# A change to a kernel

A Trainium2 kernel in Tile for eight cores. Each change is traced through the code before it is run; then its result is given, and at the end why.

## The inputs

From the reference program:

~~~python
D_MODEL = 1024
BATCH = 1
SEQ = 256
DEPTH = 1
CHUNK = 64
NORM_EPS = 1e-5
SB_HEADS = 8
SB_HEAD_DIM = 64
SB_WIDTH = SB_HEADS * SB_HEAD_DIM
Q_BLOCK = 128
POOL_WINDOWS = (2, 4, 8, 16)
POOL_GROUPS = len(POOL_WINDOWS)
POOL_GROUP_DIM = 128
POOL_WIDTH = POOL_GROUPS * POOL_GROUP_DIM
MIX_WIDTH = SB_WIDTH + POOL_WIDTH
IN_PROJ_WIDTH = 3 * SB_WIDTH + POOL_WIDTH
N_EXPERTS = 32
TOP_K = 4
D_FF = D_MODEL
SWIGLU_LIMIT = 7.0
SWIGLU_ALPHA = 1.702
EXPERT_BLOCK = 256
kernel_name = "stickbreak_pool_hybrid_moe"
_drawn_inputs = setup_float32
def setup_float32(seed: int = 0) -> dict:
    key = jax.random.key(0)
    ks = jax.random.split(key, 17)
    f32 = jnp.float32
    nrm = lambda k, shape, s: jax.random.normal(k, shape, f32) * s
    L = DEPTH
    return {
        "x": jax.random.normal(ks[0], (BATCH, SEQ, D_MODEL), f32),
        "norm1_g": 1.0 + nrm(ks[1], (L, D_MODEL), 0.02),
        "w_in": nrm(ks[2], (L, D_MODEL, IN_PROJ_WIDTH), D_MODEL ** -0.5),
        "sb_norm_g": 1.0 + nrm(ks[3], (L, SB_WIDTH), 0.02),
        "w_pool": nrm(ks[4], (L, POOL_GROUPS, POOL_GROUP_DIM, POOL_GROUP_DIM), POOL_GROUP_DIM ** -0.5),
        "pool_scale": 1.0 + nrm(ks[5], (L, POOL_GROUPS, POOL_GROUP_DIM), 0.02),
        "w_out": nrm(ks[6], (L, MIX_WIDTH, D_MODEL), MIX_WIDTH ** -0.5),
        "norm2_g": 1.0 + nrm(ks[7], (L, D_MODEL), 0.02),
        "w_router": nrm(ks[8], (L, D_MODEL, N_EXPERTS), D_MODEL ** -0.5),
        "b_router": nrm(ks[9], (L, N_EXPERTS), 0.01),
        "w_gate_up": nrm(ks[10], (L, N_EXPERTS, D_MODEL, 2 * D_FF), D_MODEL ** -0.5),
        "b_gate_up": nrm(ks[11], (L, N_EXPERTS, 2 * D_FF), 0.02),
        "w_down": nrm(ks[12], (L, N_EXPERTS, D_FF, D_MODEL), D_FF ** -0.5),
        "b_down": nrm(ks[13], (L, N_EXPERTS, D_MODEL), 0.02),
        "final_norm_g": 1.0 + nrm(ks[14], (D_MODEL,), 0.02),
    }
def setup_float32(seed=0):
    import zlib
    import numpy as np
    out = dict(_drawn_inputs(seed))
    spreads = {}
    factors = {'b_router': 2.869, 'b_gate_up': 6.653, 'b_down': 7.547, 'final_norm_g': 2.869}
    for name, (base, spread) in spreads.items():
        noise = np.random.default_rng([zlib.crc32(name.encode()), seed]).standard_normal(out[name].shape)
        drawn = base * np.exp(spread * noise) if base else spread * noise
        out[name] = __import__('jax').numpy.asarray(drawn.astype(out[name].dtype))
    for name, factor in factors.items():
        out[name] = (out[name] * factor).astype(out[name].dtype)
    return out
def setup_inputs():
    return {k: jnp.asarray(v).astype(jnp.bfloat16) for k, v in setup_float32(0).items()}
~~~

## The kernel

This version passes the check below.

~~~python
import numpy as np
import concourse.bass as bass
from concourse import mybir
BF = mybir.dt.bfloat16
F32 = mybir.dt.float32
U32 = mybir.dt.uint32
I32 = mybir.dt.int32
A = mybir.AluOpType
ACTF = mybir.ActivationFunctionType
ALL = ("core_a", "core_b", "hbm")
P = 128
CAP = 64
EPS = 1e-5
SYNC = mybir.DependencyInfo(mybir.DependencyClass.Sync, mybir.DependencyReason.DATA)
def input_shard_spec():
    return {
        "w_gate_up": (None, ALL, None, None),
        "b_gate_up": (None, ALL, None),
        "w_down": (None, ALL, None, None),
        "b_down": (None, ALL, None),
    }
def kernel(tc, ins, outs):
    nc = tc.nc
    with nc.allow_non_contiguous_dma(reason="small strided loads"):
        _body(tc, nc, ins, outs[0])
def _body(tc, nc, ins, out):
    from contextlib import ExitStack
    wtab = nc.inline_tensor(
        np.array([[2.0 ** (c // 2 + 1)] for c in range(8)], dtype=np.float32), name="wtab"
    )
    PE_, ACT_, DVE_ = mybir.EngineType.PE, mybir.EngineType.Activation, mybir.EngineType.DVE
    with ExitStack() as es:
        pers = es.enter_context(tc.sbuf_pool(name="pers", bufs=1))
        wpool = es.enter_context(tc.sbuf_pool(name="wts", bufs=3))
        es.enter_context(tc.manual_schedule(engines={PE_, ACT_, DVE_}))
        og = pers.tile([P, 2176], BF, name="og")
        recv1 = og[:].rearrange("p (c n) -> p c n", c=2)
        og8 = og[:, 0:2048].rearrange("p (a n) -> p a n", a=8)
        allh = pers.tile([P, 8, 256], BF, name="allh")
        gk = pers.tile([P, 2, 4], F32, name="gk")
        rsg = pers.tile([P, 2, 1], F32, name="rsg")
        rv = [pers.tile([P, 2, 256], BF, name=f"rv{q}") for q in range(4)]
        cc = es.enter_context(
            tc.collective(
                replica_groups=[list(range(8))],
                shared_outs=[og[:], allh[:], gk[:], rsg[:]] + [r[:] for r in rv],
                sems=9,
            )
        )
        s_rs, s_h, s_g = cc.sems[0:3]
        s_f = cc.sems[3:5]
        s_q = cc.sems[5:9]
        fs = ExitStack()
        front = fs.enter_context(tc.sbuf_pool(name="front", bufs=1))
        ps = ExitStack()
        psF = ps.enter_context(tc.psum_pool(name="psF", bufs=1))
        x_sb = front.tile([P, 2, 1024], BF, name="x_sb", tag="x4")
        gv = front.tile([8, P], BF, name="gv")
        win = front.tile([P, 8, 320], BF, name="win")
        wwin = front.tile([P, 1], F32, name="wwin")
        wo = front.tile([P, 1024], BF, name="wo")
        wr = front.tile([P, 8, 32], BF, name="wr")
        g2p = front.tile([P, 8], BF, name="g2p")
        gsb16 = front.tile([P, 2], BF, name="gsb16")
        wpl = front.tile([P, 64], BF, name="wpl")
        xq = front.tile([32, 1024], BF, name="xq")
        br = front.tile([32, 32], BF, name="br")
        gf = pers.tile([P, 256], BF, name="gf")
        g4 = front.tile([4, 2, 256], BF, name="g4")
        sel4 = front.tile([4, 4, 32], BF, name="sel4")
        bgu = pers.tile([P, 2048], BF, name="bgu")
        bdn = pers.tile([P, 1024], BF, name="bdn")
        dmy = pers.tile([1, 2], F32, name="dmy")
        nc.vector.memset(dmy[:], 0.0)
        nc.scalar.activation(dmy[:, 1:2], dmy[:, 0:1], ACTF.Sigmoid)
        nhalf = pers.tile([P, 1], F32, name="nhalf")
        nc.vector.memset(nhalf[:], -0.5)
        d0i = front.tile([P, P], I32, name="d0i", tag="d0i")
        nc.gpsimd.iota(d0i[:], pattern=[[1, P]], base=0, channel_multiplier=-1)
        dts = front.tile([P, 2, 256], F32, name="dts", tag="aT")
        nc.gpsimd.iota(dts[:], pattern=[[-128, 2], [1, 256]], base=0, channel_multiplier=-1, allow_small_or_imprecise_dtypes=True)
        tp1 = front.tile([P, 256], F32, name="tp1", tag="keep")
        nc.gpsimd.iota(tp1[:], pattern=[[1, 256]], base=1, channel_multiplier=0, allow_small_or_imprecise_dtypes=True)
        iot = pers.tile([P, 64], F32, name="iot")
        nc.gpsimd.iota(iot[:], pattern=[[1, 64]], base=0, channel_multiplier=0, allow_small_or_imprecise_dtypes=True)
        nc.gpsimd.memset(sel4[:], 1.0)
        nc.gpsimd.affine_select(
            out=sel4[:], in_=sel4[:], pattern=[[-1, 4], [0, 32]], compare_op=A.is_equal, fill=0.0, base=0, channel_multiplier=1
        )
        nc.gpsimd.memset(bgu[:], 0.0)
        nc.gpsimd.memset(bdn[:], 0.0)
        wdmas = []
        def load(dst, src):
            return tc.keep_in_program_order(nc.sync.dma_start(out=dst, in_=src))
        def wload(dst, src, ahead=3):
            d = load(dst, src)
            if len(wdmas) >= ahead:
                tc.add_manual_dep(d.ins, wdmas[-ahead].ins.name, SYNC, reason="keep the DMA queue short")
            wdmas.append(d)
        xv = ins["x"][0].rearrange("(c p) d -> p c d", p=P)
        for c in range(2):
            load(x_sb[:, c], xv[:, c])
        load(gv[:], ins["norm1_g"][0].rearrange("(k p) -> k p", p=P))
        pid_a = nc.scalar.partition_id()
        wiv = ins["w_in"][0].rearrange("(k p) n -> p k n", p=P)
        for j in range(3):
            nc.scalar.dma_start(out=win[:, :, 64 * j : 64 * j + 64], in_=wiv[:, :, bass.ds(pid_a * 64 + 512 * j, 64)])
        nc.scalar.dma_start(out=win[:, :, 192:320], in_=wiv[:, :, bass.ds((pid_a // 2) * 128 + 1536, 128)])
        pid = nc.sync.partition_id()
        grp = pid // 2
        load(wwin[:], wtab[bass.ds(pid, 1), :].to_broadcast([P, 1]))
        def late_loads():
            load(wo[0:64], ins["w_out"][0, bass.ds(pid * 64, 64), :])
            yield
            load(wo[64:128], ins["w_out"][0, bass.ds(pid * 64 + 512, 64), :])
            load(g2p[:], ins["norm2_g"][0].rearrange("(p k) -> p k", p=P))
            load(wr[:], ins["w_router"][0].rearrange("(p k) e -> p k e", p=P))
            yield
            load(
                gsb16[0:64, 0:1],
                ins["sb_norm_g"][0, bass.ds(pid * 64, 64)].rearrange("(p o) -> p o", o=1),
            )
            load(
                gsb16[64:128, 1:2],
                ins["pool_scale"][0].rearrange("g d -> (g d)")[bass.ds(pid * 64, 64)].rearrange("(p o) -> p o", o=1),
            )
            yield
            load(
                wpl[:],
                ins["w_pool"][0].rearrange("g c d -> (g c) d")[bass.ds(grp * 128, 128), bass.ds((pid % 2) * 64, 64)],
            )
            yield
            for c in range(2):
                load(xq[c * 16 : c * 16 + 16], ins["x"][0, bass.ds(pid * 32, 32), :].rearrange("(t c) n -> c t n", c=2)[c])
            yield
            load(g4[:, 0], ins["norm2_g"][0].rearrange("(q n) -> q n", q=4))
            load(g4[:, 1], ins["final_norm_g"].rearrange("(q n) -> q n", q=4))
            yield
            load(br[:], ins["b_router"][0:1, :].to_broadcast([32, 32]))
            load(bgu[0:4], ins["b_gate_up"][0])
            load(bdn[0:4], ins["b_down"][0])
        more = late_loads()
        wg, wd = [], []
        for e in range(4):
            g = wpool.tile([P, 8, 2048], BF, name="wg")
            d = wpool.tile([P, 8, 1024], BF, name="wd")
            gsrc = ins["w_gate_up"][0, e].rearrange("(k p) n -> p k n", p=P)
            dsrc = ins["w_down"][0, e].rearrange("(k p) n -> p k n", p=P)
            for i in range(8):
                if e < 3:
                    wload(g[:, i], gsrc[:, i])
                else:
                    b, j, ks = i // 4, i // 2 % 2, slice(i % 2 * 4, i % 2 * 4 + 4)
                    o = slice(j * 1024 + b * 512, j * 1024 + b * 512 + 512)
                    wload(g[:, ks, o], gsrc[:, ks, o])
                if e + i > 0:
                    next(more, None)
            for q in (0, 2, 1, 3):
                for ks in [slice(0, 8)] if e < 3 or q < 3 else [slice(0, 4), slice(4, 6), slice(6, 8)]:
                    wload(d[:, ks, q * 256 : q * 256 + 256], dsrc[:, ks, q * 256 : q * 256 + 256], 3 if ks.start < 6 else 4)
                next(more, None)
            wg.append(g)
            wd.append(d)
        def rsqrt(dst, src, scale, sbuf=False):
            eng = nc.gpsimd if sbuf else nc.vector
            eng.tensor_scalar(dst, src, scale, EPS, A.mult, A.add)
            nc.gpsimd.tensor_tensor(dst, dst, nhalf[:].to_broadcast(list(dst.shape)), A.pow)
        warm = front.tile([P, 512], BF, name="warm", tag="mpool")
        nc.vector.memset(warm[:], 0.0)
        wm_ps = psF.tile([P, 512], F32, name="wm_ps", tag="b4")
        for i in range(7):
            nc.tensor.matmul(wm_ps[:], warm[:, 0:128], warm[:], start=True, stop=True)
        d0 = front.tile([P, P], F32, name="d0", tag="d0")
        nc.vector.tensor_copy(d0[:], d0i[:])
        ident = pers.tile([P, P], BF, name="ident")
        nc.vector.tensor_scalar(ident[:], d0[:], 0.0, None, A.is_equal)
        identf = pers.tile([P, P], F32, name="identf")
        nc.vector.tensor_scalar(identf[:], d0[:], 0.0, None, A.is_equal)
        inv = front.tile([P, 384], F32, name="inv", tag="inv")
        nc.vector.memset(inv[:, 128:256], 0.0)
        nc.vector.tensor_scalar(inv[:, 0:128], d0[:], 0.0, None, A.is_ge)
        nc.vector.tensor_scalar(inv[:, 256:384], d0[:], 0.0, None, A.is_ge)
        neg = front.tile([P, 384], BF, name="neg", tag="neg")
        nc.vector.tensor_scalar(neg[:], inv[:], -1e30, None, A.mult)
        gT_ps = psF.tile([P, 8], BF, name="gT_ps", tag="b7")
        nc.tensor.transpose(gT_ps[:], gv[:], ident[0:8, 0:8])
        gT = front.tile([P, 8], F32, name="gT")
        ss1 = front.tile([P, 2], F32, name="ss1")
        rs1 = front.tile([P, 2], F32, name="rs1")
        junk = front.tile([P, 1024], BF, name="junk", tag="mpool")
        junk2 = front.tile([P, 1024], BF, name="junk2", tag="qkT")
        nc.scalar.activation(junk[:], x_sb[:, 0], ACTF.Square, accum_out=ss1[:, 0:1])
        nc.vector.scalar_tensor_tensor(
            junk2[:], x_sb[:, 1], 1.0, x_sb[:, 1], A.mult, A.mult, accum_out=ss1[:, 1:2]
        )
        nc.vector.tensor_copy(gT[:], gT_ps[:])
        rsqrt(rs1[:], ss1[:], 1.0 / 1024, True)
        hi = front.tile([P, 8, 256], BF, name="hi", tag="hi")
        lo = front.tile([P, 8, 256], BF, name="lo", tag="lo")
        xT_ps = [psF.tile([P, 2, 256], BF, name=f"xT_ps{i}", tag=f"b{i}") for i in range(4)]
        korder = (0, 2, 4, 6, 1, 3, 5, 7)
        for k in korder:
            o = xT_ps[k // 2][:, k % 2]
            for c in range(2):
                nc.tensor.transpose(o[:, c * 128 : c * 128 + 128], x_sb[:, c, k * 128 : k * 128 + 128], ident[:])
            nc.scalar.activation(hi[:, k], o, ACTF.Copy, scale=gT[:, k : k + 1])
            nc.vector.scalar_tensor_tensor(lo[:, k], o, gT[:, k : k + 1], hi[:, k], A.mult, A.subtract)
        rr_ps = psF.tile([P, 256], F32, name="rr_ps", tag="b7")
        for c in range(2):
            nc.tensor.matmul(
                rr_ps[:, c * 128 : c * 128 + 128], rs1[:, c : c + 1].to_broadcast([P, P]), identf[:], start=True, stop=True
            )
        rr = front.tile([P, 256], F32, name="rr", tag="rr")
        nc.scalar.activation(rr[:], rr_ps[:], ACTF.Copy)
        icnt = front.tile([P, 256], F32, name="icnt", tag="qkT")
        nc.vector.tensor_scalar(icnt[:], tp1[:], wwin[:], None, A.min)
        nc.vector.reciprocal(icnt[:], icnt[:])
        mpool = front.tile([P, 2, 256], F32, name="mpool", tag="mpool")
        late = front.tile([P, 1024], F32, name="late", tag="lo")
        nc.vector.tensor_scalar(mpool[:], dts[:], wwin[:], None, A.is_lt)
        nc.vector.scalar_tensor_tensor(mpool[:], dts[:], 0.0, mpool[:], A.is_ge, A.mult)
        nc.vector.tensor_tensor(mpool[:], mpool[:], icnt[:].unsqueeze(1).to_broadcast([P, 2, 256]), A.mult)
        nc.vector.scalar_tensor_tensor(mpool[:], dts[:], 0.0, mpool[:], A.is_equal, A.subtract)
        qk_ps = psF.tile([P, 256], F32, name="qk_ps", tag="b4")
        vu_ps = [psF.tile([P, 192], F32, name=f"vu_ps{c}", tag=f"b{5 + c}") for c in range(2)]
        for n, k in enumerate(korder):
            for i, xt in enumerate((hi, lo)):
                nc.tensor.matmul(qk_ps[:], win[:, k, 0:128], xt[:, k], start=n + i == 0, stop=n + i == 8)
        for c in range(2):
            for n, k in enumerate(korder):
                for i, xt in enumerate((hi, lo)):
                    nc.tensor.matmul(
                        vu_ps[c][:], xt[:, k, c * 128 : c * 128 + 128], win[:, k, 128:320], start=n + i == 0, stop=n + i == 8
                    )
        woT_ps = psF.tile([P, 8, P], BF, name="woT_ps", tag="b2")
        qkT = front.tile([64, 2, 256], F32, name="qkT", tag="qkT")
        nc.vector.tensor_tensor(qkT[:, 0], qk_ps[0:64], rr[0:64], A.mult)
        nc.vector.tensor_tensor(qkT[:, 1], qk_ps[64:128], rr[64:128], A.mult)
        vu = front.tile([P, 2, 192], F32, name="vu")
        for c in range(2):
            nc.scalar.activation(vu[:, c], vu_ps[c][:], ACTF.Copy, scale=rs1[:, c : c + 1])
        z_ps = psF.tile([P, 384], F32, name="z_ps", tag="b0")
        nc.tensor.matmul(z_ps[:], ident[:], neg[:], start=True, stop=False)
        nc.tensor.matmul(z_ps[:, 0:128], qkT[:, 0, 0:128], qkT[:, 1, 0:128], start=False, stop=False)
        nc.tensor.matmul(z_ps[:, 128:384], qkT[:, 0, 128:256], qkT[:, 1, :], start=False, stop=True)
        for k in range(8):
            nc.tensor.transpose(woT_ps[:, k], wo[:].rearrange("m (p k) -> m k p", k=8)[:, k], ident[:])
        keep = front.tile([P, 384], F32, name="keep", tag="keep")
        beta = front.tile([P, 384], F32, name="beta", tag="beta")
        nc.scalar.activation(keep[:], z_ps[:], ACTF.Sigmoid, scale=-0.125)
        nc.scalar.activation(beta[:], z_ps[:], ACTF.Sigmoid, scale=0.125)
        pk = front.tile([P, 385], F32, name="pk", tag="hi")
        nc.gpsimd.memset(pk[:, 384:385], 1.0)
        nc.vector.tensor_tensor_scan(pk[:, 383::-1], keep[:, ::-1], inv[:, ::-1], 1.0, A.mult, A.max)
        nc.vector.tensor_tensor(beta[:], beta[:], pk[:, 1:385], A.mult)
        mp_ps = psF.tile([P, 256], F32, name="mp_ps", tag="b1")
        for sc in range(2):
            nc.tensor.matmul(mp_ps[:], vu[:, sc, 64:192], mpool[:, sc], start=sc == 0, stop=sc == 1)
        g2T = front.tile([P, 8], F32, name="g2T")
        nc.scalar.activation(g2T[:], g2p[:], ACTF.Copy)
        wrf = front.tile([P, 8, 32], F32, name="wrf", tag="qkT")
        wrh = front.tile([P, 2, 8, 32], BF, name="wrh", tag="rr")
        nc.gpsimd.tensor_tensor(wrf[:], wr[:], g2T[:].unsqueeze(2).to_broadcast([P, 8, 32]), A.mult)
        nc.gpsimd.tensor_copy(wrh[:, 0], wrf[:])
        nc.gpsimd.tensor_tensor(wrh[:, 1], wrf[:], wrh[:, 0], A.subtract)
        mp = late[:, 0:256]
        nc.scalar.activation(mp, mp_ps[:], ACTF.Copy, scale=-1.0)
        woT = front.tile([P, 8, P], BF, name="woT", tag="hi")
        nc.scalar.activation(woT[:], woT_ps[:], ACTF.Copy)
        gsc = front.tile([P, 2], F32, name="gsc")
        nc.vector.tensor_copy(gsc[0:64, 0:1], gsb16[0:64, 0:1])
        nc.vector.tensor_copy(gsc[64:128, 1:2], gsb16[64:128, 1:2])
        wplf = front.tile([P, 64], F32, name="wplf")
        nc.vector.tensor_copy(wplf[:], wpl[:])
        aT_ps = psF.tile([P, 384], F32, name="aT_ps", tag="b3")
        for i in range(3):
            nc.tensor.transpose(aT_ps[:, i * 128 : i * 128 + 128], beta[:, i * 128 : i * 128 + 128], identf[:])
        aT = front.tile([P, 384], F32, name="aT", tag="aT")
        nc.vector.tensor_copy(aT[:], aT_ps[:])
        sb_ps = psF.tile([P, 2, 64], F32, name="sb_ps", tag="b4")
        nc.tensor.matmul(sb_ps[:, 0], aT[:, 0:128], vu[:, 0, 0:64], start=True, stop=True)
        nc.tensor.matmul(sb_ps[:, 1], aT[:, 128:256], vu[:, 0, 0:64], start=True, stop=False)
        nc.tensor.matmul(sb_ps[:, 1], aT[:, 256:384], vu[:, 1, 0:64], start=False, stop=True)
        ssb = front.tile([P, 2], F32, name="ssb")
        rsb = front.tile([P, 2], F32, name="rsb")
        jk2 = front.tile([P, 2, 64], F32, name="jk2", tag="d0")
        for c in range(2):
            nc.scalar.activation(jk2[:, c], sb_ps[:, c], ACTF.Square, accum_out=ssb[:, c : c + 1])
        rsqrt(rsb[:], ssb[:], 1.0 / 64, True)
        sbT_ps = psF.tile([64, 256], F32, name="sbT_ps", tag="b5")
        nc.tensor.matmul(sbT_ps[:], vu[:, 0, 0:64], aT[:, 0:256], start=True, stop=False)
        nc.tensor.matmul(sbT_ps[:, 128:256], vu[:, 1, 0:64], aT[:, 256:384], start=False, stop=True)
        pl_ps = psF.tile([P, 256], F32, name="pl_ps", tag="b1")
        nc.tensor.matmul(pl_ps[64:128], wplf[:], mp, start=True, stop=True)
        mixT = late[:, 256:512]
        sbg = late[0:64, 512:768]
        mixb = front.tile([P, 256], BF, name="mixb")
        nc.scalar.activation(sbg, sbT_ps[:], ACTF.Copy, scale=gsc[0:64, 0:1])
        nc.vector.tensor_scalar(mixT[64:128], pl_ps[64:128], gsc[64:128, 1:2], None, A.mult)
        nc.scalar.activation(mixb[64:128], mixT[64:128], ACTF.Copy)
        v_ps = psF.tile([P, 32], F32, name="v_ps", tag="b2")
        for k in range(8):
            for i in range(2):
                nc.tensor.matmul(v_ps[:], woT[:, k], wrh[:, i, k], start=k + i == 0, stop=k + i == 8)
        vr = front.tile([P, 32], F32, name="vr")
        nc.scalar.activation(vr[:], v_ps[:], ACTF.Copy)
        rb_ps = psF.tile([64, 256], F32, name="rb_ps", tag="b7")
        for c in range(2):
            nc.tensor.matmul(
                rb_ps[:, c * 128 : c * 128 + 128], rsb[:, c : c + 1].to_broadcast([P, 64]), identf[:], start=True, stop=True
            )
        nc.vector.tensor_tensor(mixb[0:64], sbg, rb_ps[:], A.mult)
        nc.vector.tensor_tensor(mixT[0:64], sbg, rb_ps[:], A.mult)
        part = front.tile([P, 2, 1088], BF, name="part", tag="x4")
        mv = mixb[:].rearrange("m (p c) -> m c p", c=2)
        mvf = mixT.rearrange("m (p c) -> m c p", c=2)
        pa_ps = []
        for c in range(2):
            for n in range(2):
                o = psF.tile([P, 512], F32, name="pa_ps", tag=("b0", "b2", "b3", "b5")[c * 2 + n])
                nc.tensor.matmul(o[:], mv[:, c], wo[:, n * 512 : n * 512 + 512], start=True, stop=True)
                pa_ps.append(o)
        pl2_ps = psF.tile([P, 2, 32], F32, name="pl2_ps", tag="b4")
        for c in range(2):
            nc.tensor.matmul(pl2_ps[:, c], mvf[:, c], vr[:], start=True, stop=True)
        for c in range(2):
            nc.vector.tensor_copy(part[:, c, 0:512], pa_ps[c * 2][:])
            nc.scalar.activation(part[:, c, 512:1024], pa_ps[c * 2 + 1][:], ACTF.Copy)
        nc.scalar.activation(part[:, :, 1024:1088].bitcast(F32), pl2_ps[:], ACTF.Copy)
        inc = cc.remote_dma_broadcast_einops(recv1.bitcast(F32), part[:].bitcast(F32), remote_sem=s_rs, rearrange="R (S t) c n -> S (R t) c n")
        onesb = pers.tile([P, P], BF, name="onesb")
        nc.gpsimd.memset(onesb[:], 1.0)
        lb = pers.tile([P, P], BF, name="lb")
        nc.vector.tensor_scalar(lb[:], d0i[:], 0.0, None, A.is_gt)
        tmod = front.tile([P, P], I32, name="tmod", tag="inv")
        nc.vector.tensor_scalar(tmod[:], d0i[:], 31, None, A.bitwise_and)
        t16 = front.tile([P, 16], I32, name="t16")
        nc.vector.tensor_scalar(t16[:], d0i[:, 0:16], 15, None, A.bitwise_and)
        bq = pers.tile([P, P], F32, name="bq")
        nc.vector.tensor_scalar(bq[:], tmod[:], 0.0, None, A.is_equal)
        self_ = front.tile([P, 2, 32], F32, name="self_")
        nc.vector.memset(self_[:], 0.0)
        for c in range(2):
            nc.vector.tensor_scalar(self_[:, c, c * 16 : c * 16 + 16], t16[:], 0.0, None, A.is_equal)
        sel = pers.tile([P, 2, 32], BF, name="sel")
        nc.vector.tensor_copy(sel[:], self_[:])
        oh = pers.tile([P, 4, 64], BF, name="oh")
        nc.gpsimd.memset(oh[:], 1.0)
        nc.gpsimd.affine_select(
            out=oh[:], in_=oh[:], pattern=[[-1, 4], [0, 64]], compare_op=A.is_equal, fill=0.0, base=0, channel_multiplier=1
        )
        xqT_ps = psF.tile([P, 8, 32], BF, name="xqT_ps", tag="b7")
        for k in range(8):
            nc.tensor.transpose(xqT_ps[:, k], xq[:].rearrange("t (p k) -> t k p", k=8)[:, k], ident[0:32, 0:32])
        xqT = late[:, 768:1024].bitcast(BF)[:, 0:256].rearrange("p (k n) -> p k n", k=8)
        nc.scalar.activation(xqT, xqT_ps[:], ACTF.Copy)
        g_ps = psF.tile([P, 2, 256], F32, name="g_ps", tag="b4")
        for i in range(2):
            nc.tensor.matmul(g_ps[:, i], sel4[:].rearrange("k q t -> k (q t)"), g4[:, i], start=True, stop=True)
        nc.scalar.activation(gf[:], g_ps[:, 1], ACTF.Copy)
        x2_ps = psF.tile([P, 256], F32, name="x2_ps", tag="b1")
        for q in range(4):
            nc.tensor.matmul(
                x2_ps[q * 32 : q * 32 + 32], ident[0:32, 0:32], xq[:, q * 256 : q * 256 + 256], start=True, stop=False, tile_position=(0, q * 32)
            )
        lg_ps = psF.tile([32, 32], F32, name="lg_ps", tag="b6")
        for k in range(8):
            for i in range(2):
                nc.tensor.matmul(lg_ps[:], xqT[:, k], wrh[:, i, k], start=k + i == 0, stop=False)
        cc.wait_inc(s_rs, inc, acquire=[og[:]])
        for q in range(4):
            for c in range(2):
                nc.tensor.matmul(
                    x2_ps[q * 32 : q * 32 + 32], sel[:, c], recv1[:, c, q * 256 : q * 256 + 256],
                    start=False, stop=c == 1, tile_position=(0, q * 32),
                )
        ss2 = front.tile([P, 1], F32, name="ss2")
        jk3 = front.tile([P, 256], BF, name="jk3", tag="mpool")
        nc.scalar.activation(jk3[:], x2_ps[:], ACTF.Square, accum_out=ss2[:])
        for c in range(2):
            nc.tensor.matmul(lg_ps[:], self_[:, c], recv1[:, c, 1024:1088].bitcast(F32), start=False, stop=c == 1)
        tot_ps = psF.tile([P, 1], F32, name="tot_ps", tag="b7")
        nc.tensor.matmul(tot_ps[:], bq[:], ss2[:], start=True, stop=True)
        rs2 = front.tile([P, 1], F32, name="rs2")
        brf = front.tile([32, 32], F32, name="brf")
        nc.vector.tensor_copy(brf[:], br[:])
        rsqrt(rs2[:], tot_ps[:], 1.0 / 1024)
        x2 = front.tile([P, 256], F32, name="x2", tag="aT")
        nc.vector.tensor_copy(x2[:], x2_ps[:])
        x2hl = pers.tile([P, 2, 256], BF, name="x2hl")
        h2 = front.tile([P, 256], BF, name="h2")
        nc.vector.scalar_tensor_tensor(h2[:], x2[:], rs2[:], g_ps[:, 0], A.mult, A.mult)
        inc = cc.remote_dma_broadcast_einops(
            allh[:], h2[:], remote_sem=s_h, repeat="R (a t) n -> S (R t) a n", sizes={"a": 8, "t": 16}
        )
        cc.wait_inc(s_h, inc, acquire=[allh[:]])
        nc.gpsimd.tensor_copy(x2hl[:, 0], x2[:])
        nc.gpsimd.tensor_tensor(x2hl[:, 1], x2[:], x2hl[:, 0], A.subtract)
        lg = front.tile([32, 32], F32, name="lg")
        nc.vector.scalar_tensor_tensor(lg[:], lg_ps[:], rs2[0:32], brf[:], A.mult, A.add)
        m8 = front.tile([32, 8], F32, name="m8")
        nc.vector.max(m8[:], lg[:])
        ix = front.tile([32, 8], U32, name="ix")
        nc.vector.max_index(ix[:], m8[:], lg[:])
        nm = front.tile([32, 1], F32, name="nm")
        nc.vector.tensor_scalar(nm[:], m8[:, 0:1], -1.0, None, A.mult)
        ex = front.tile([32, 4], F32, name="ex")
        en = front.tile([32, 4], F32, name="en")
        sm = front.tile([32, 1], F32, name="sm")
        nc.scalar.activation(en[:], m8[:, 0:4], ACTF.Sigmoid, bias=m8[:, 0:1], scale=-1.0)
        nc.scalar.activation(ex[:], m8[:, 0:4], ACTF.Sigmoid, bias=nm[:])
        ixf = front.tile([32, 8], F32, name="ixf")
        nc.vector.tensor_copy(ixf[:], ix[:])
        t3 = front.tile([32, 32, 4], F32, name="t3", tag="neg")
        nc.vector.tensor_tensor(
            t3[:], iot[0:32, 0:32].unsqueeze(2).to_broadcast([32, 32, 4]), ixf[:, 0:4].unsqueeze(1).to_broadcast([32, 32, 4]), A.is_equal
        )
        nc.vector.reciprocal(en[:], en[:])
        nc.vector.tensor_tensor(ex[:], ex[:], en[:], A.mult)
        nc.vector.tensor_reduce(sm[:], ex[:], axis=mybir.AxisListType.X, op=A.add)
        nc.vector.reciprocal(sm[:], sm[:])
        nc.vector.tensor_scalar(ex[:], ex[:], sm[:], None, A.mult)
        nc.vector.tensor_tensor(t3[:], t3[:], ex[:].unsqueeze(1).to_broadcast([32, 32, 4]), A.mult)
        gl = front.tile([32, 32], F32, name="gl")
        nc.vector.tensor_reduce(gl[:], t3[:], axis=mybir.AxisListType.X, op=A.add)
        inc = cc.remote_dma_broadcast_einops(
            gk[:], gl[:], remote_sem=s_g, rearrange="R (c t) (S e) -> S (R t) c e", sizes={"c": 2, "S": 8}
        )
        cc.wait_inc(s_g, inc, acquire=[gk[:]])
        ps.close()
        fs.close()
        moe = es.enter_context(tc.sbuf_pool(name="moe", bufs=1))
        ps = ExitStack()
        psC = ps.enter_context(tc.psum_pool(name="psC", bufs=1))
        mk = moe.tile([P, 2, 4], F32, name="mk")
        mkb = moe.tile([P, 2, 4], BF, name="mkb")
        nc.vector.tensor_scalar(mk[:], gk[:], 0.0, None, A.is_gt)
        nc.vector.tensor_copy(mkb[:], mk[:])
        pos_ps = psC.tile([P, 3, 4], F32, name="pos_ps")
        for c in range(2):
            nc.tensor.matmul(pos_ps[:, 2], onesb[:], mkb[:, c], start=c == 0, stop=c == 1)
        nc.tensor.matmul(pos_ps[:, 0], lb[:], mkb[:, 0], start=True, stop=True)
        nc.tensor.matmul(pos_ps[:, 1], lb[:], mkb[:, 1], start=True, stop=False)
        nc.tensor.matmul(pos_ps[:, 1], onesb[:], mkb[:, 0], start=False, stop=True)
        posm = moe.tile([P, 2, 4], F32, name="posm")
        nc.vector.scalar_tensor_tensor(posm[:], pos_ps[:, 0:2], 1.0, mk[:], A.add, A.mult)
        nc.vector.tensor_scalar(posm[:], posm[:], -1.0, None, A.add)
        eq = moe.tile([P, 2, 4, 64], BF, name="eq")
        for c in range(2):
            nc.vector.tensor_tensor(
                eq[:, c], iot[:].unsqueeze(1).to_broadcast([P, 4, 64]), posm[:, c].unsqueeze(2).to_broadcast([P, 4, 64]), A.is_equal
            )
        most = moe.tile([1, 1], F32, name="most")
        over = moe.tile([1, 1], I32, name="over")
        nc.vector.tensor_reduce(most[:], pos_ps[0:1, 2], axis=mybir.AxisListType.X, op=A.max)
        nc.vector.tensor_scalar(over[:], most[:], CAP + 0.5, None, A.is_gt)
        gb = moe.tile([P, 2, 4], BF, name="gb")
        nc.vector.tensor_copy(gb[:], gk[:])
        pg = moe.tile([P, 2, 4, 2, 64], BF, name="pg")
        for c in range(2):
            for dup in range(2):
                nc.gpsimd.tensor_tensor(
                    pg[:, c, :, dup], eq[:, c], gb[:, c].unsqueeze(2).to_broadcast([P, 4, 64]), A.mult
                )
        xg = moe.tile([P, 8, 256], BF, name="xg")
        for i in range(4):
            xg_ps = psC.tile([P, 2, 256], F32, name=f"xg_ps{i}")
            for hh in range(2):
                for c in range(2):
                    nc.tensor.matmul(
                        xg_ps[:, hh], allh[:, i * 2 + c, hh * 128 : hh * 128 + 128], eq[:, c].rearrange("p e s -> p (e s)"),
                        start=c == 0, stop=c == 1,
                    )
            if i % 2:
                nc.scalar.activation(xg[:, 2 * i : 2 * i + 2], xg_ps[:], ACTF.Copy)
            else:
                nc.vector.tensor_copy(xg[:, 2 * i : 2 * i + 2], xg_ps[:])
        ps.close()
        psD = es.enter_context(tc.psum_pool(name="psD", bufs=1))
        wk = es.enter_context(tc.sbuf_pool(name="wk", bufs=2))
        pgt = moe.tile([P, 4, 2, P], BF, name="pgt")
        cmb = [[psD.tile([P, 2, 2, 128], F32, name=f"cmb{i}{dh}") for dh in range(2)] for i in range(2)]
        def combine(e, q, ys):
            for c in range(2):
                for dh in range(2):
                    nc.tensor.matmul(
                        cmb[q // 2][dh][:, q % 2, c], pgt[dh * 64 : dh * 64 + 64, e, c], ys[dh * 64 : dh * 64 + 64],
                        start=e == 0 and c + q % 2 == 0, stop=e == 3, tile_position=(dh * 64, 0), skip_group_check=True,
                    )
        def gate_up(e, out, j, hh, o, n):
            a = j * 1024 + hh * 512 + o
            tp = (0, hh * 64)
            yield lambda: nc.tensor.matmul(out, oh[:, e], bgu[:, a : a + n], start=True, stop=False, tile_position=tp)
            for k in range(8):
                yield lambda: nc.tensor.matmul(
                    out, xg[:, k, e * 64 : e * 64 + 64], wg[e][:, k, a : a + n], start=False, stop=k == 7, tile_position=tp
                )
        def down(e, ht, out, qs, dh):
            tp = (0, dh * 64)
            wdv = wd[e][:].rearrange("p k (q h n) -> p k q h n", q=4, h=2)
            bdv = bdn[:].rearrange("p (q h n) -> p q h n", q=4, h=2)
            yield lambda: nc.tensor.matmul(out, oh[:, e], bdv[:, qs, dh], start=True, stop=False, tile_position=tp)
            for f in range(8):
                hh, j = (f // 4, f % 4) if e < 3 else (f // 2 % 2, f // 4 * 2 + f % 2)
                yield lambda: nc.tensor.matmul(
                    out, ht[:, j, hh * 64 : hh * 64 + 64], wdv[:, f, qs, dh], start=False, stop=f == 7, tile_position=tp
                )
        def together(*streams, at=None):
            for i, fns in enumerate(zip(*streams)):
                if at and i in at:
                    at[i]()
                for fn in fns:
                    fn()
        def keep_warm(out, n):
            for _ in range(n):
                nc.tensor.matmul(out, ident[:], warm2[:, 0 : out.shape[-1]], start=True, stop=True)
        warm2 = moe.tile([P, 256], BF, name="warm2")
        nc.gpsimd.memset(warm2[:], 0.0)
        hts = {}
        def transposed(e, ha, gs):
            if e not in hts:
                hts[e] = psD.tile([P, 4, P], BF, name="ht_ps"), wk.tile([P, 4, P], BF, name="ht")
            ht_ps, ht = hts[e]
            js = range(gs.start // 128, gs.stop // 128)
            for j in js:
                nc.tensor.transpose(ht_ps[:, j], ha[:, j * 128 : j * 128 + 128], ident[:])
            nc.scalar.activation(ht[:, js.start : js.stop], ht_ps[:, js.start : js.stop], ACTF.Copy)
        def act_tiles():
            return [wk.tile([P, 512], dt, name=n) for n, dt in (("gt", F32), ("up", F32), ("sg", F32), ("ha", BF))]
        def first_half(e, at=None):
            gu = [psD.tile([P, 512], F32, name=n) for n in ("guA", "guB")]
            together(*[gate_up(e, gu[j][hh * 64 : hh * 64 + 64], j, hh, 0, 512) for j in range(2) for hh in range(2)], at=at)
            gt, up, sg, ha = act_tiles()
            nc.vector.tensor_scalar(gt[:], gu[0][:], 7.0, None, A.min)
            nc.scalar.activation(sg[:], gt[:], ACTF.Sigmoid, scale=1.702)
            nc.vector.tensor_scalar(up[:], gu[1][:], 7.0, -7.0, A.min, A.max)
            nc.vector.scalar_tensor_tensor(up[:], up[:], 1.0, gt[:], A.add, A.mult)
            nc.vector.tensor_tensor(ha[:], up[:], sg[:], A.mult)
            return ha
        def down_all(e, tag="y_ps", at=None):
            y_ps = psD.tile([P, 4, 128], F32, name="y_ps", tag=tag)
            ys = wk.tile([P, 4, 128], BF, name="ys")
            together(*[down(e, hts[e][1], y_ps[dh * 64 : dh * 64 + 64], slice(0, 4), dh) for dh in range(2)], at=at)
            nc.vector.tensor_copy(ys[:], y_ps[:])
            return ys
        def combine_all(e, ys):
            for q in range(4):
                combine(e, q, ys[:, q])
        def full_T(e, ha):
            return lambda: transposed(e, ha, slice(0, 512))
        ha0 = first_half(0)
        pgt_ps = psD.tile([P, 4, 2, P], BF, name="pgt_ps", tag="y_ps")
        for e in range(4):
            for c in range(2):
                nc.tensor.transpose(pgt_ps[:, e, c], pg[:, c, e].rearrange("p a s -> p (a s)"), ident[:])
        nc.vector.tensor_copy(pgt[:], pgt_ps[:])
        ha1 = first_half(1, at={6: full_T(0, ha0)})
        ys0 = down_all(0)
        ha2 = first_half(2, at={2: lambda: combine_all(0, ys0), 6: full_T(1, ha1)})
        ys1 = down_all(1, at={7: full_T(2, ha2)})
        combine_all(1, ys1)
        ys2 = down_all(2, tag="guB")
        flag = nc.values_load(over[0:1, 0:1], engines=(PE_, ACT_, DVE_), min_val=0, max_val=1)
        with tc.If(flag > 0, preferred_fallthrough_block=True):
            _overflow(tc, nc, ins, wpool, psD, allh, gk, posm, ident, oh, bgu, bdn, cmb)
        e = 3
        gt, up, sg, ha = act_tiles()
        def block(b, j, tag, at=None):
            g = psD.tile([P, 256], F32, name=f"g{j}", tag=tag)
            if b == 1:
                keep_warm(g[:], 6)
            together(*[gate_up(e, g[hh * 64 : hh * 64 + 64], j, hh, b * 512 - hh * 256, 256) for hh in range(2)], at=at)
            bs = slice(b * 256, b * 256 + 256)
            if j == 0:
                nc.vector.tensor_scalar(gt[:, bs], g[:], 7.0, None, A.min)
                nc.scalar.activation(sg[:, bs], gt[:, bs], ACTF.Sigmoid, scale=1.702)
                nc.vector.tensor_tensor(gt[:, bs], gt[:, bs], sg[:, bs], A.mult)
            else:
                nc.vector.tensor_scalar(up[:, bs], g[:], 7.0, -7.0, A.min, A.max)
                nc.vector.scalar_tensor_tensor(ha[:, bs], up[:, bs], 1.0, gt[:, bs], A.add, A.mult)
        block(0, 0, "guA")
        combine_all(2, ys2)
        block(0, 1, "y_ps")
        xo = {}
        def residual(qs, tag):
            t = psD.tile([P, 256], F32, name="xo_ps", tag=tag)
            for q in qs:
                xo[q] = t[q * 32 : q * 32 + 32]
                for i in range(2):
                    nc.tensor.matmul(
                        xo[q], ident[:, q * 32 : q * 32 + 32], x2hl[:, i], start=i == 0, stop=False, tile_position=(0, q * 32)
                    )
        residual((0,), "guB")
        block(1, 0, "guA", at={4: lambda: transposed(e, ha, slice(0, 256))})
        block(1, 1, "y_ps")
        ssf = moe.tile([P, 1], F32, name="ssf")
        jk = moe.tile([P, 256], BF, name="jk")
        order = (0, 2, 1, 3)
        incs, ys3 = {}, {}
        def last_down(i, at=None):
            q = order[i]
            y_ps = psD.tile([P, 128], F32, name="y_ps3", tag=("guA", "y_ps")[i % 2])
            keep_warm(y_ps[:], (6, 3, 0, 0)[i])
            ys3[q] = wk.tile([P, 128], BF, name="ys3")
            together(*[down(e, hts[e][1], y_ps[dh * 64 : dh * 64 + 64], q, dh) for dh in range(2)], at=at)
            nc.vector.tensor_copy(ys3[q][:], y_ps[:])
        def send(i):
            q = order[i]
            combine(e, q, ys3[q][:])
            cb = wk.tile([P, 2, 2, 128], BF, name="cb", bufs=4)
            nc.vector.tensor_copy(cb[:, :, 0], cmb[q // 2][0][:, q % 2])
            nc.scalar.activation(cb[:, :, 1], cmb[q // 2][1][:, q % 2], ACTF.Copy)
            incs[q] = cc.remote_dma_broadcast_einops(
                rv[q][:], cb[:].rearrange("p c h n -> p c (h n)"), remote_sem=s_q[q],
                rearrange="R (S t) c n -> S (R t) c n",
            )
        last_down(0, at={5: lambda: transposed(e, ha, slice(256, 512))})
        epst = moe.tile([P, 1], F32, name="epst")
        nc.gpsimd.memset(epst[:], EPS)
        nc.scalar.activation(dmy[:, 1:2], dmy[:, 0:1], ACTF.Sqrt)
        oo = moe.tile([P, 256], BF, name="oo")
        inc_o = []
        def receive(i):
            q = order[i]
            cc.wait_inc(s_q[q], incs[q], acquire=[rv[q][:]])
            for c in range(2):
                nc.tensor.matmul(xo[q], sel[:, c], rv[q][:, c], start=False, stop=c == 1, tile_position=(0, q * 32))
        def gather(i):
            q = order[i]
            qp = slice(q * 32, q * 32 + 32)
            if i == 3:
                nc.scalar.activation(jk[qp], xo[q], ACTF.Square, accum_out=ssf[qp])
            nc.vector.tensor_tensor(oo[qp], xo[q], gf[qp], A.mult)
            if i < 3:
                nc.scalar.activation(jk[qp], xo[q], ACTF.Square, accum_out=ssf[qp])
            inc_o.append(
                cc.remote_dma_broadcast_einops(
                    og8[:, 2 * q : 2 * q + 2], oo[qp], remote_sem=s_f[0], repeat="R (c t) n -> S (R t) c n", sizes={"c": 2, "t": 16}
                )
            )
        for i in range(1, 4):
            last_down(i)
            send(i - 1)
            if i == 1:
                residual((2,), "ht_ps")
        receive(0)
        send(3)
        residual((1,), "cmb00")
        residual((3,), "cmb01")
        gather(0)
        for i in range(1, 4):
            receive(i)
            gather(i)
        totf = psD.tile([P, 1], F32, name="totf", tag="y_ps")
        nc.tensor.matmul(totf[:], bq[:], ssf[:], start=True, stop=True)
        rsf = moe.tile([P, 1], F32, name="rsf")
        nc.scalar.activation(rsf[:], totf[:], ACTF.Sqrt, bias=epst[:], scale=1.0 / 1024)
        nc.vector.reciprocal(rsf[:], rsf[:])
        inc_r = cc.remote_dma_broadcast_einops(
            rsg[:], rsf[0:32], remote_sem=s_f[1], repeat="R (c t) n -> S (R t) c n", sizes={"c": 2, "t": 16}
        )
        ov = out[0].rearrange("(p c) n -> p c n", c=2)
        ogv = og8.rearrange("p (q c) n -> p c q n", c=2)
        cc.wait_inc(s_f[0], sum(inc_o), acquire=[og8])
        cc.wait_inc(s_f[1], inc_r, acquire=[rsg[:]])
        res = moe.tile([P, 2, 4, 256], BF, name="res")
        for c in range(2):
            for h, eng in enumerate((nc.sync, nc.scalar)):
                qs = slice(h * 2, h * 2 + 2)
                nc.vector.tensor_scalar(res[:, c, qs], ogv[:, c, qs], rsg[:, c], None, A.mult)
                eng.dma_start(out=ov[:, c, h * 512 : h * 512 + 512], in_=res[:, c, qs].rearrange("p q n -> p (q n)"))
def _overflow(tc, nc, ins, wpool, psum, allh, gk, posm, ident, oh, bgu, bdn, cmb):
    area = wpool.tile([P, 8, 2048], BF, name="wg")
    ws = wpool.tile([P, 8, 1024], BF, name="wd")
    flat = area[:].rearrange("p a b -> p (a b)")
    def part(lo, hi, dt=BF):
        return flat[:, lo:hi] if dt == BF else flat[:, lo:hi].bitcast(dt)
    hT = part(0, 2048).rearrange("p (k c n) -> p k c n", k=8, c=2)
    fT = part(2048, 4096).rearrange("p (k c n) -> p k c n", k=8, c=2)
    acc = part(4096, 8192, F32).rearrange("p (c n) -> p c n", c=2)
    accb = part(8192, 10240).rearrange("p (c n) -> p c n", c=2)
    gt, up, sg = (part(10240 + 512 * i, 10752 + 512 * i, F32) for i in range(3))
    ha = part(11776, 12032)
    gm = part(12032, 12048, F32).rearrange("p (c e) -> p c e", c=2)
    arrived = tc.alloc_semaphore("ov_arrived")
    def load(pairs):
        with tc.tile_critical(done={(arrived, 16 * len(pairs)): [ws]}):
            for dst, src in pairs:
                nc.scalar.dma_start(out=dst, in_=src).then_inc(arrived, 16)
    nc.vector.tensor_scalar(gm, posm[:], CAP - 0.5, None, A.is_gt)
    nc.vector.tensor_tensor(gm, gm, gk[:], A.mult)
    nc.vector.memset(acc, 0.0)
    for i in range(4):
        t_ps = psum.tile([P, 2, 2, P], BF, name="ov_t", tag="ht_ps")
        for hh in range(2):
            for c in range(2):
                nc.tensor.transpose(t_ps[:, hh, c], allh[:, i * 2 + c, hh * 128 : hh * 128 + 128], ident[:])
        nc.vector.tensor_copy(hT[:, 2 * i : 2 * i + 2], t_ps[:])
    for e in range(4):
        one = oh[:, e, 0:1].to_broadcast([P, P])
        gsrc = ins["w_gate_up"][0, e].rearrange("(k p) n -> p k n", p=P)
        dsrc = ins["w_down"][0, e].rearrange("(k p) n -> p k n", p=P)
        for b in range(4):
            load([(ws[:, :, j * 256 : j * 256 + 256], gsrc[:, :, j * 1024 + b * 256 : j * 1024 + b * 256 + 256]) for j in range(2)])
            for c in range(2):
                gu = [psum.tile([P, 256], F32, name=f"ov_gu{j}", tag=("guA", "guB")[j]) for j in range(2)]
                for j in range(2):
                    o = j * 1024 + b * 256
                    nc.tensor.matmul(gu[j][:], one, bgu[:, o : o + 256], start=True, stop=False)
                    for k in range(8):
                        nc.tensor.matmul(gu[j][:], hT[:, k, c], ws[:, k, j * 256 : j * 256 + 256], start=False, stop=k == 7)
                nc.vector.tensor_scalar(gt, gu[0][:], 7.0, None, A.min)
                nc.scalar.activation(sg, gt, ACTF.Sigmoid, scale=1.702)
                nc.vector.tensor_scalar(up, gu[1][:], 7.0, -7.0, A.min, A.max)
                nc.vector.scalar_tensor_tensor(up, up, 1.0, gt, A.add, A.mult)
                nc.vector.tensor_tensor(ha, up, sg, A.mult)
                t_ps = psum.tile([P, 2, P], BF, name="ov_t", tag="ht_ps")
                for hh in range(2):
                    nc.tensor.transpose(t_ps[:, hh], ha[:, hh * 128 : hh * 128 + 128], ident[:])
                nc.vector.tensor_copy(fT[:, 2 * b : 2 * b + 2, c], t_ps[:])
        for n in range(2):
            ns = slice(n * 512, n * 512 + 512)
            load([(ws[:, :, 0:512], dsrc[:, :, ns])])
            for c in range(2):
                y = psum.tile([P, 512], F32, name="ov_y", tag="y_ps")
                nc.tensor.matmul(y[:], one, bdn[:, ns], start=True, stop=False)
                for f in range(8):
                    nc.tensor.matmul(y[:], fT[:, f, c], ws[:, f, 0:512], start=False, stop=f == 7)
                nc.vector.scalar_tensor_tensor(acc[:, c, ns], y[:], gm[:, c, e : e + 1], acc[:, c, ns], A.mult, A.add)
    nc.vector.tensor_copy(accb, acc)
    av = accb.rearrange("p c (i r h n) -> p i h r c n", i=2, r=2, h=2)
    for i in range(2):
        for dh in range(2):
            nc.tensor.matmul(cmb[i][dh][:], ident[:], av[:, i, dh], start=False, stop=False, skip_group_check=True)
    nc.tensor.addr_align(256)
~~~

## The check

Each version is built for the chip and then run in the instruction-level simulator with its race detector on. The run must end, and the outputs must be finite and agree with the reference within bounds. A version can fail by a data race, a semaphore race, a deadlock, NaN or inf, wrong values, a read of memory that it has not written, or a refusal by the build. The simulator fills memory that was never written with NaN and refuses most reads of bytes that still belong to an earlier tile. Tile gives a tile its slot at its first write; tiles of one tag take their slots in the order in which the code first writes them, while other ready work may be reordered; a deadlock over slots is found when the kernel is built.

## Change 1, to the kernel above

~~~diff
--- before.py
+++ after.py
@@ -26,7 +26,7 @@
 def _body(tc, nc, ins, out):
     from contextlib import ExitStack
     wtab = nc.inline_tensor(
-        np.array([[2.0 ** (c // 2 + 1)] for c in range(8)], dtype=np.float32), name="wtab"
+        np.array([[2.0 ** (c // 2 + 1), 32.0 * c] for c in range(8)], dtype=np.float32), name="wtab"
     )
     PE_, ACT_, DVE_ = mybir.EngineType.PE, mybir.EngineType.Activation, mybir.EngineType.DVE
     with ExitStack() as es:
@@ -57,7 +57,8 @@
         x_sb = front.tile([P, 2, 1024], BF, name="x_sb", tag="x4")
         gv = front.tile([8, P], BF, name="gv")
         win = front.tile([P, 8, 320], BF, name="win")
-        wwin = front.tile([P, 1], F32, name="wwin")
+        wpid = front.tile([P, 2], F32, name="wpid")
+        wwin = wpid[:, 0:1]
         wo = front.tile([P, 1024], BF, name="wo")
         wr = front.tile([P, 8, 32], BF, name="wr")
         g2p = front.tile([P, 8], BF, name="g2p")
@@ -81,6 +82,8 @@
         nc.gpsimd.iota(dts[:], pattern=[[-128, 2], [1, 256]], base=0, channel_multiplier=-1, allow_small_or_imprecise_dtypes=True)
         tp1 = front.tile([P, 256], F32, name="tp1", tag="keep")
         nc.gpsimd.iota(tp1[:], pattern=[[1, 256]], base=1, channel_multiplier=0, allow_small_or_imprecise_dtypes=True)
+        own = front.tile([P, 2, 2, 16], F32, name="own")
+        nc.gpsimd.iota(own[:], pattern=[[128, 2], [-1, 2], [-2, 16]], base=0, channel_multiplier=1, allow_small_or_imprecise_dtypes=True)
         iot = pers.tile([P, 64], F32, name="iot")
         nc.gpsimd.iota(iot[:], pattern=[[1, 64]], base=0, channel_multiplier=0, allow_small_or_imprecise_dtypes=True)
         nc.gpsimd.memset(sel4[:], 1.0)
@@ -108,7 +111,7 @@
         nc.scalar.dma_start(out=win[:, :, 192:320], in_=wiv[:, :, bass.ds((pid_a // 2) * 128 + 1536, 128)])
         pid = nc.sync.partition_id()
         grp = pid // 2
-        load(wwin[:], wtab[bass.ds(pid, 1), :].to_broadcast([P, 1]))
+        load(wpid[:], wtab[bass.ds(pid, 1), :].to_broadcast([P, 2]))
         def late_loads():
             load(wo[0:64], ins["w_out"][0, bass.ds(pid * 64, 64), :])
             yield
@@ -129,9 +132,6 @@
                 wpl[:],
                 ins["w_pool"][0].rearrange("g c d -> (g c) d")[bass.ds(grp * 128, 128), bass.ds((pid % 2) * 64, 64)],
             )
-            yield
-            for c in range(2):
-                load(xq[c * 16 : c * 16 + 16], ins["x"][0, bass.ds(pid * 32, 32), :].rearrange("(t c) n -> c t n", c=2)[c])
             yield
             load(g4[:, 0], ins["norm2_g"][0].rearrange("(q n) -> q n", q=4))
             load(g4[:, 1], ins["final_norm_g"].rearrange("(q n) -> q n", q=4))
@@ -212,12 +212,14 @@
             )
         rr = front.tile([P, 256], F32, name="rr", tag="rr")
         nc.scalar.activation(rr[:], rr_ps[:], ACTF.Copy)
+        selx = front.tile([P, 2, 32], BF, name="selx")
+        nc.vector.tensor_scalar(selx[:], own[:].rearrange("p a c t -> p a (c t)"), wpid[:, 1:2], None, A.is_equal)
         icnt = front.tile([P, 256], F32, name="icnt", tag="qkT")
-        nc.vector.tensor_scalar(icnt[:], tp1[:], wwin[:], None, A.min)
+        nc.vector.tensor_scalar(icnt[:], tp1[:], wwin, None, A.min)
         nc.vector.reciprocal(icnt[:], icnt[:])
         mpool = front.tile([P, 2, 256], F32, name="mpool", tag="mpool")
         late = front.tile([P, 1024], F32, name="late", tag="lo")
-        nc.vector.tensor_scalar(mpool[:], dts[:], wwin[:], None, A.is_lt)
+        nc.vector.tensor_scalar(mpool[:], dts[:], wwin, None, A.is_lt)
         nc.vector.scalar_tensor_tensor(mpool[:], dts[:], 0.0, mpool[:], A.is_ge, A.mult)
         nc.vector.tensor_tensor(mpool[:], mpool[:], icnt[:].unsqueeze(1).to_broadcast([P, 2, 256]), A.mult)
         nc.vector.scalar_tensor_tensor(mpool[:], dts[:], 0.0, mpool[:], A.is_equal, A.subtract)
@@ -245,6 +247,10 @@
         nc.tensor.matmul(z_ps[:, 128:384], qkT[:, 0, 128:256], qkT[:, 1, :], start=False, stop=True)
         for k in range(8):
             nc.tensor.transpose(woT_ps[:, k], wo[:].rearrange("m (p k) -> m k p", k=8)[:, k], ident[:])
+        xq_ps = [psF.tile([32, 512], F32, name=f"xq_ps{n}", tag=("b4", "b6")[n]) for n in range(2)]
+        for n in range(2):
+            for c in range(2):
+                nc.tensor.matmul(xq_ps[n][:], selx[:, c], x_sb[:, c, n * 512 : n * 512 + 512], start=c == 0, stop=c == 1)
         keep = front.tile([P, 384], F32, name="keep", tag="keep")
         beta = front.tile([P, 384], F32, name="beta", tag="beta")
         nc.scalar.activation(keep[:], z_ps[:], ACTF.Sigmoid, scale=-0.125)
@@ -267,6 +273,8 @@
         nc.scalar.activation(mp, mp_ps[:], ACTF.Copy, scale=-1.0)
         woT = front.tile([P, 8, P], BF, name="woT", tag="hi")
         nc.scalar.activation(woT[:], woT_ps[:], ACTF.Copy)
+        for n in range(2):
+            nc.scalar.activation(xq[:, n * 512 : n * 512 + 512], xq_ps[n][:], ACTF.Copy)
         gsc = front.tile([P, 2], F32, name="gsc")
         nc.vector.tensor_copy(gsc[0:64, 0:1], gsb16[0:64, 0:1])
         nc.vector.tensor_copy(gsc[64:128, 1:2], gsb16[64:128, 1:2])
@@ -628,10 +636,10 @@
         def gather(i):
             q = order[i]
             qp = slice(q * 32, q * 32 + 32)
-            if i == 3:
+            if i >= 2:
                 nc.scalar.activation(jk[qp], xo[q], ACTF.Square, accum_out=ssf[qp])
             nc.vector.tensor_tensor(oo[qp], xo[q], gf[qp], A.mult)
-            if i < 3:
+            if i < 2:
                 nc.scalar.activation(jk[qp], xo[q], ACTF.Square, accum_out=ssf[qp])
             inc_o.append(
                 cc.remote_dma_broadcast_einops(
@@ -664,11 +672,10 @@
         cc.wait_inc(s_f[0], sum(inc_o), acquire=[og8])
         cc.wait_inc(s_f[1], inc_r, acquire=[rsg[:]])
         res = moe.tile([P, 2, 4, 256], BF, name="res")
-        for c in range(2):
-            for h, eng in enumerate((nc.sync, nc.scalar)):
-                qs = slice(h * 2, h * 2 + 2)
-                nc.vector.tensor_scalar(res[:, c, qs], ogv[:, c, qs], rsg[:, c], None, A.mult)
-                eng.dma_start(out=ov[:, c, h * 512 : h * 512 + 512], in_=res[:, c, qs].rearrange("p q n -> p (q n)"))
+        for n, (c, qs) in enumerate(((0, slice(0, 1)), (0, slice(1, 2)), (0, slice(2, 4)), (1, slice(0, 2)), (1, slice(2, 4)))):
+            eng = (nc.sync, nc.scalar)[n % 2]
+            nc.vector.tensor_scalar(res[:, c, qs], ogv[:, c, qs], rsg[:, c], None, A.mult)
+            eng.dma_start(out=ov[:, c, qs.start * 256 : qs.stop * 256], in_=res[:, c, qs].rearrange("p q n -> p (q n)"))
 def _overflow(tc, nc, ins, wpool, psum, allh, gk, posm, ident, oh, bgu, bdn, cmb):
     area = wpool.tile([P, 8, 2048], BF, name="wg")
     ws = wpool.tile([P, 8, 1024], BF, name="wd")
~~~

### Trace

1. The hunks, in order.
 - `wtab` grows from [8,1] to [8,2], with column 1 = `32.0 * c`.
 - `wwin` becomes an AP, column 0 of the new `wpid` [P,2] F32.
 - `own` [P,2,2,16] F32 is new, written by a GpSimd iota.
 - The `wtab` load now fills `wpid` through `to_broadcast([P, 2])`.
 - `late_loads` loses the two `xq` loads and one `yield`.
 - `selx` [P,2,32] BF is new, written on VectorE; two reads become `wwin`.
 - `xq_ps` is two [32,512] F32 PSUM tiles, tags b4 and b6, with four matmuls reading `x_sb` (tag x4).
 - Two ScalarE copies now write `xq`.
 - `gather` swaps the Square and the multiply for i=2.
 - The output loop has five pieces instead of four, over `res` and `ov`.

2. `wpid`. Row pid of `wtab` is (2^(pid//2+1), 32·pid). For pid 0 it is (2, 0), for pid 3 (4, 96), for pid 7 (16, 224). Is `wwin` still read in the old way? Both uses, in `icnt` and `mpool`, are edited to `wwin` without `[:]`, and it stays a [P,1] F32 operand. Both columns come from the one DMA `load(wpid[:], ...)`. The source [1,2] broadcast to [P,2] has the form of the `br` load, one row repeated over partitions. A DMA source may repeat, by the Trainium skill's DMA page, and each destination element is named once.

3. `own` and `selx`. The iota gives own[p,a,c,t] = p + 128a − c − 2t. `selx` is 1 where this equals 32·pid, that is p + 128a = 32·pid + 2t + c.
 - For pid 0, c=0, t=0: p=0, a=0. The last, c=1, t=15: 31.
 - For pid 3, c=1, t=4: 96+8+1 = 105, a=0.
 - For pid 7, c=1, t=15: 224+31 = 255, so a=1, p=127.
 
 Each column is hit exactly once. The magnitudes are below 2^24, so the F32 comparison is exact. The merged view `p a (c t)` has column c·16+t.

4. Does row c·16+t agree with the removed load? That load took rows `pid*32..` as "(t c) n -> c t n", so xq[c·16+t] = x[32·pid + 2t + c]. `x_sb` holds "(c p) d -> p c d", so global row 128a+p sits at x_sb[p,a]. `matmul(xq_ps[n], selx[:, c], x_sb[:, c, ...])` uses that index as a, summing over both halves with `start=c == 0`, `stop=c == 1`. The result is one bf16 value times 1 plus zeros, exact in F32 and again in the bf16 copy. The values match the loaded ones.

5. Legality of the matmul. Both operands are bf16 in SBUF, K=128, M=32, N=512 F32: 2048 bytes, exactly one bank, the output limit on the Trainium skill's PSUM page. Each group opens with its own start in its own bank. No other group is open in b4 or b6: `qk_ps` stopped at n+i=8 and `vu_ps[1]` likewise.

6. Slots and a possible cycle. Tag b4 runs wm_ps, qk_ps, xq_ps0, sb_ps, pl2_ps, g_ps. Tag b6 runs vu_ps1, xq_ps1, lg_ps. `xq_ps0` waits for the `qkT` multiplies on VectorE; `xq_ps1` waits for the `vu[:, 1]` copy on ScalarE. Both are written earlier in the code.
 
 Does `sb_ps`, which waits for the ScalarE copy `xq[:, 0:512]`, close a loop? ScalarE before that copy runs keep, beta, g2T, mp and woT. `mp` needs `mp_ps`, which TensorE issues before the `aT` transposes and `sb_ps`; `woT` needs `woT_ps`, earlier still. `mp_ps` needs `mpool` and `vu`, both earlier. None needs `sb_ps`, so the chain is acyclic. `lg_ps` comes much later.

7. Tag x4. `part` takes the slot of `x_sb`. Its first write is `nc.vector.tensor_copy(part[:, c, 0:512], pa_ps[0])`, after the mix. The new matmuls sit before `keep`, earlier in TensorE's order, so the slot's release merely includes four more readers. Nothing before them needs `part`. No stale read follows.

8. `xq` readers. `xqT_ps` transposes and the `x2_ps` matmuls read all 1024 columns of 32 partitions. The two copies write 0:512 and 512:1024, n=0 and 1, on partitions 0 to 31. Both are written before those readers in the code, so Tile adds the wait.

9. Removed loads. Seven segments of `late_loads` become six. The calls in `next(more, None)` for e=0 begin at i=1, so i=1..6 run all six. `g4`, `br`, `bgu` and `bdn` are still loaded; the `bgu[0:4]` load overwrites an earlier memset, as Tile orders by access. No semaphore count was hand-written around these loads.

10. SBUF space. `own` adds 256 bytes and `selx` 128; `wpid` goes from 4 to 8, both padded to 32. The total is near the limit, so it is summed.
 - `wts`: 3·(32768+16384) = 147456.
 - `pers`: og 4352, allh 4096, rv 4096, bgu 4096, bdn 2048, x2hl 1024, gf, identf, bq, oh 4·512, iot, ident, onesb, lb 4·256, sel 128, gk 32, rsg, dmy, nhalf 3·32: 23040.
 - `front`, large slots: x4 4352, win 5120, hi 4096, lo 4096, wo 2048, xq 2048, aT 2048, mpool 2048, qkT 2048, keep, inv, beta, vu 4·1536, rr 1024, g4 1024, neg 768: 36864.
 - `front`, middle: d0i, d0, wr, mixb, h2 5·512 = 2560; gv, sel4, wplf, self_, own 5·256 = 1280; wpl, vr, brf, lg, gl, selx 6·128 = 768; br, t16 128: 4736.
 - `front`, 32-byte slots: wpid, g2p, gsb16, gT, ss1, rs1, g2T, gsc, ssb, rsb, ss2, rs2, m8, ix, nm, ex, en, sm, ixf: 19·32 = 608.
 
 `front` is 42208, and the sum is 212704. The Trainium skill's SBUF page gives about 208 KiB usable, 212992. It fits by 288 bytes on that figure; the figure is marked approximate, which leaves a small risk of refusal.

11. `gather`. For i=2, q=1: ScalarE's Square into jk[32:64], ssf[32:64], then VectorE's multiply into `oo`. Both read `xo[1]` in one bank; could they collide? Tile serializes two engines on one bank of a tensor, so the code order only changes who goes first. i=0,1 keep the multiply first, i=3 the Square. All four `ssf` slices are still written before `totf`. `sum(inc_o)` still has four terms.

12. Output. Pieces: c=0 columns 0:256, 256:512, 512:1024; c=1 columns 0:512, 512:1024. They are disjoint and cover 2·1024. Engines alternate sync, scalar, sync, scalar, sync. Source `res[:, c, qs]` is qs-length·256 contiguous, equal to the destination slice width. Each DMA waits on its VectorE write through Tile; both acquires precede the multiplies. A slice 0:1 keeps its dimension, so the rearrange is legal.

13. Engine neighbours. `selx` sits on VectorE ahead of `icnt`, which already waits on the same `wpid` DMA; `own` comes from GpSimd, whose iotas wait on nothing new. Its pointer scalar `wpid[:, 1:2]` is F32 on the same start partition as `own`.

14. Weighing. No ordering, value or slot fault was found. The riskiest new access is `xq`, produced from `x_sb` through `selx`; it closes with own = p + 128a − c − 2t equal to 32·pid and with the two copies covering all 1024 columns. The only residual doubt is the SBUF margin. The forecast is a pass.

Verdict before the run: it passes the check (chance of passing: 88 in 100).

### Result

The version passed the check.

## Why change 1 passed

A near version deadlocked:

~~~text
concourse.bass_interp.DeadlockException: Deadlock detected!
Tile d0_246 (needed by I-247, InstTensorCopy from kernel.py::174) is waiting for a slot of tag 'd0' (without tag= or offset=, a tile's tag is its name) of pool 'front' (bufs=1); all of that tag's slots are held by own_146.
Tile wg_220 (needed by I-222, InstDMACopy from kernel.py::97) is waiting for a slot of tag 'wg' (without tag= or offset=, a tile's tag is its name) of pool 'wts' (bufs=3); all of that tag's slots are held by wg_166, wg_192, wg_206.
If the tiles on a line above must be live at the same time, raise bufs= for their tag or give some of them another tag.
[cut]
~~~

From that version to this one:

~~~diff
--- before.py
+++ after.py
@@ -83,5 +83,5 @@
         tp1 = front.tile([P, 256], F32, name="tp1", tag="keep")
         nc.gpsimd.iota(tp1[:], pattern=[[1, 256]], base=1, channel_multiplier=0, allow_small_or_imprecise_dtypes=True)
-        own = front.tile([P, 2, 2, 16], F32, name="own", tag="d0")
+        own = front.tile([P, 2, 2, 16], F32, name="own")
         nc.gpsimd.iota(own[:], pattern=[[128, 2], [-1, 2], [-2, 16]], base=0, channel_multiplier=1, allow_small_or_imprecise_dtypes=True)
         iot = pers.tile([P, 64], F32, name="iot")
~~~

The version holds because `own` has a slot of its own. It is written early by `nc.gpsimd.iota(own[:], ...)` and read once, by the `selx` instruction on VectorE. In the program text, VectorE reaches `nc.vector.tensor_copy(d0[:], d0i[:])` well before `selx`.

In the near version `own` carried `tag="d0"` in a pool with `bufs=1`. First writes follow code order, so `own` took the only slot, and `d0` could have it only after `selx` had read `own`. VectorE is named in `tc.manual_schedule(engines={PE_, ACT_, DVE_})`, likely holding it to the written order, so `selx` could not move ahead of the copy. The copy waited for a slot that only a later instruction on its own queue could free.

The message says this: `d0_246`, needed by an `InstTensorCopy`, waits while `own_146` holds tag `d0`. The second line is likely a consequence: the fourth `wg` needs TensorE to finish with the first, and TensorE's work needs `ident`, made from `d0`.

The deciding rule, that with `bufs=1` a tag has one slot and its tiles take it in the order in which the code first writes them, comes from the message and the slot rule stated under the check. With the default tag `own`, `d0` meets an empty slot.

On a chip. No chip run of this version is shown, and a pass in the simulator leaves that open.

The trace in hindsight. The forecast was right. Steps 3 and 4 decided the values, and step 6 the PSUM slots. The recount of step 10 gives the same 212704 bytes; the pass settles its doubt about the fit in this build. The trace counted `own` as a separate 256-byte slot in step 10 and placed `selx` ahead of `icnt` on VectorE in step 13, but never asked which tag `own` holds until `selx` runs, the one place where the near version broke. No step turned on left-out lines.

To carry over. When a change adds a tile written early and read late, check its tag: in a pool with one buffer, no other tile of that tag may be first written, on the in-order engine that does the late read, between the new tile's first write and that read.
